# Hybrid two-attention transformer layer with top-4 routed mixture-of-experts feed-forward

A Trainium2 kernel in raw Bass, and a series of changes to it. Each change is traced through the code, then its result is given.

The kernel normalises 256 tokens, projects them through ten weight chunks, runs eight stick-breaking heads and eight softmax heads with a relative bias, gates and projects the result, and then runs a top-4 mixture of 32 experts and a final norm. All five engines run their own instruction streams, and every dependence between them is a semaphore count. On the vector, scalar and GpSimd engines a helper `link` adds one to a step semaphore and waits for it, which orders an instruction before the next one on the same engine. Weights stream through a ring of twelve slots, first for the chunks and then for the experts, whose loop gathers token rows with one-hot matmuls, applies SwiGLU, and scatters the results into banks 0 to 3. When an expert has more than 64 tokens, `more_passes` repeats the expert loop with the slot numbers shifted by 64.

## The inputs

The reference program's inputs, by name, type and shape:

~~~text
x: float32 [1, 256, 1024]
norm_mix_g: float32 [1, 1024]
w_in: float32 [1, 1024, 5120]
w_proj_sb: float32 [1, 512, 1024]
w_proj_moba: float32 [1, 512, 1024]
w_out: float32 [1, 1024, 1024]
rel_bias: float32 [32, 8]
norm_ffn_g: float32 [1, 1024]
w_router: float32 [1, 1024, 32]
b_router: float32 [1, 32]
w_gate_up: float32 [1, 32, 1024, 2048]
b_gate_up: float32 [1, 32, 2048]
w_down: float32 [1, 32, 1024, 1024]
b_down: float32 [1, 32, 1024]
norm_final_g: float32 [1024]
~~~

## The kernel

This version passes the check below. Parts that the changes do not touch are left out, as marked.

~~~python
from contextlib import ExitStack
import numpy as np
import concourse.bass as bass
from concourse import mybir
ALU = mybir.AluOpType
ACT = mybir.ActivationFunctionType
F32 = mybir.dt.float32
BF16 = mybir.dt.bfloat16
I32 = mybir.dt.int32
U32 = mybir.dt.uint32
AX_X = mybir.AxisListType.X
P = 128
HEAD_DIM = 64
REL_MAX_DIST = 128
TOP_K = 4
SWIGLU_LIMIT = 7.0
SWIGLU_ALPHA = 1.702
RMS_EPS = 1e-6
MASKED = -1.0e30
SLOTS = 64
def bucket_rows(buckets, width):
    dist = np.arange(width) - (P - 1)
    n = np.maximum(dist, 0)
    exact = buckets // 2
    ratio = np.log(np.maximum(n, 1).astype(np.float64) / exact) / np.log(REL_MAX_DIST / exact)
    large = np.minimum(exact + (ratio * (buckets - exact) + 1e-9).astype(np.int64), buckets - 1)
    bucket = np.where(n < exact, n, large)
    rows = (np.arange(buckets)[:, None] == bucket[None, :]) & (dist >= 0)[None, :]
    return rows.astype(np.float32)
def hybrid_layer(nc, x, norm_mix_g, w_in, w_proj_sb, w_proj_moba, w_out, rel_bias, norm_ffn_g,
                 w_router, b_router, w_gate_up, b_gate_up, w_down, b_down, norm_final_g,
                 bucket_onehot, out):
    D = x.shape[2]
    T = x.shape[1]
    NT = T // P
    KD = D // P
    HSB = w_proj_sb.shape[1] // HEAD_DIM
    HMB = w_proj_moba.shape[1] // HEAD_DIM
    NH = HSB + HMB
    HALF = D // 2
    E = w_router.shape[2]
    BUCKETS = rel_bias.shape[0]
    UW = bucket_onehot.shape[1]
    SCALE = HEAD_DIM ** -0.5
    RING = 12
    SLOT = 2 * D
    CH = 512
    NCH = w_in.shape[2] // CH
    TRI = 3 * P
    assert NT == 2 and KD == 8 and HSB == 8 and HMB == 8 and NCH == 10 and E == 32 and CH == HALF
    Q_SB, K_SB, V_SB, Q_MB, K_MB, V_MB = range(6)
# ... lines 52 to 65 left out
    NU = len(units)
    PLACE = {c: c % 6 for c in range(NCH)}
    LAST_UNIT = {c: max(n for n, u in enumerate(units) if u[1] == c) for c in range(NCH)}
    ctx = ExitStack()
    with ctx:
        def sb(name, shape, dt=F32):
            return ctx.enter_context(nc.sbuf_tensor(name, shape, dt))
        def sem(name):
            return ctx.enter_context(nc.semaphore(name))
        bank = [ctx.enter_context(nc.psum_tensor(f"bank{i}", [P, 512], F32)) for i in range(8)]
# ... lines 76 to 102 left out
        expert_sel = sb("expert_sel", [3 * E, SLOTS], BF16)
        grow = sb("grow", [2 * KD, P])
        gcol = sb("gcol", [P, 2 * KD])
        stat = sb("stat", [P, 64])
        rel_sb = sb("rel_sb", [BUCKETS, HMB])
        b_rout = sb("b_rout", [E, 1])
        mx = sb("mx", [P, 2, 2])
        nmx = sb("nmx", [P, 2, 2])
        rs = sb("rs", [P, 2, 2])
        rr = sb("rr", [P, 2, 2])
        rout = sb("rout", [P, NT, E])
        sel = sb("sel", [P, NT, E])
        selb = sb("selb", [P, NT, E], BF16)
        gate_w = sb("gate_w", [P, NT, E])
        pick = sb("pick", [P, NT, E])
        rank = sb("rank", [P, NT, E + 1])
        gate_p = sb("gate_p", [P, NT, E + 1])
        eno = sb("eno", [P, E])
        top = sb("top", [P, NT, 8])
        topi = sb("topi", [P, NT, 8], U32)
        topf = sb("topf", [P, NT, 8])
        topp = sb("topp", [P, NT, 8])
        cnt_i = sb("cnt_i", [P, 1], I32)
        cnt_f = sb("cnt_f", [P, 1])
        pieces = [qkT[:, 4 * i:4 * i + 4, :].bitcast(BF16).rearrange("p a b -> p (a b)")
                  .rearrange("p (t d) -> p t d", t=NT) for i in range(3)]
        gate_t = gates[:, 0, 0:CH]
        sig_t = gates[:, 0, CH:2 * CH]
        up_t = gates[:, 0, 2 * CH:3 * CH]
        h_t = gates[:, 0, 3 * CH:4 * CH]
        y_t = gates[:, 1, 0:CH]
        xeT = gates[:, 1, CH:2 * CH].rearrange("p (k s) -> p k s", k=KD)
        hT = gates[:, 1, 2 * CH:3 * CH].rearrange("p (c s) -> p c s", c=4)
        gateT = yT[0:E, 0, :]
        hot_sb = att_w[0:BUCKETS, 0, :]
        u_sb = att_e[0:HMB, 0, :]
        logitT = yT[0:E, 1, :]
        bdown_sb = bias[0:E, 0:4, :].rearrange("p a b -> p (a b)")
        res2 = values[:, :, :]
        u_dram = nc.dram_tensor("u_scratch", (HMB, UW), F32, kind="Internal").ap()
        def chunk_w(c):
            u = PLACE[c]
            return ring[:, 2 * u:2 * u + 2, :].rearrange("p a b -> p (a b)").rearrange("p (k n) -> p k n", k=KD)
        def flat(u0, u1):
            return ring[:, 2 * u0:2 * u1, :].rearrange("p a b -> p (a b)")
        wp_sb = flat(4, 5).rearrange("p (k n) -> p k n", k=4)
        wp_mb = flat(5, 6).rearrange("p (k n) -> p k n", k=4)
        wo_sb = flat(0, 2).rearrange("p (k n) -> p k n", k=KD)
        x_in = sem("x_in")
        small_in = sem("small_in")
        late_in = sem("late_in")
        chunk_in = [sem(f"chunk_in{c}") for c in range(NCH)]
        proj_in = sem("proj_in")
        wout_in = sem("wout_in")
        slot_in = [sem(f"slot_in{s}") for s in range(RING)]
        consts = sem("consts")
        consts2 = sem("consts2")
        gcol_ps = sem("gcol_ps")
        gcol_rd = sem("gcol_rd")
        u_ps = sem("u_ps")
        u_rd = sem("u_rd")
        u_out = sem("u_out")
        bias_in = sem("bias_in")
        ssq = sem("ssq")
        rms_var = sem("rms_var")
        rms_std = sem("rms_std")
        scaled_rd = sem("scaled_rd")
        trans_ps = sem("trans_ps")
        cols_rd = sem("cols_rd")
        unit_ps = sem("unit_ps")
        unit_rd = sem("unit_rd")
        z_ps = sem("z_ps")
        ln_rd = sem("ln_rd")
        softplus = sem("softplus")
        keep_rd = sem("keep_rd")
        mid_ps = sem("mid_ps")
        weight_raw = sem("weight_raw")
        weights_rd = sem("weights_rd")
        probT_rd = sem("probT_rd")
        score_rd = sem("score_rd")
        prob_raw = sem("prob_raw")
        prob_rd = sem("prob_rd")
        pv_ps = sem("pv_ps")
        pv_rd = sem("pv_rd")
        sigm_rd = sem("sigm_rd")
# ... lines 188 to 212 left out
        hT_rd = sem("hT_rd")
        gT_ps = sem("gT_ps")
        gT_rd = sem("gT_rd")
        y_rd = sem("y_rd")
        scattered = sem("scattered")
# ... lines 218 to 222 left out
        out_rd = sem("out_rd")
        out_done = sem("out_done")
        block = ctx.enter_context(nc.Block())
        def more_passes(eng, body):
            eng.wait_ge(count_rd, 1)
            largest = eng.value_load(cnt_i[0:1, 0:1], min_val=0, max_val=T)
            with eng.Fori(1, T // SLOTS) as r:
                with eng.If(largest > r * SLOTS):
                    body(r)
        @block.sync
        def _(sp):
            xt = x[0].rearrange("(t p) d -> p t d", p=P)
            def load_chunk(c):
                sp.dma_start(chunk_w(c), w_in[0].rearrange("(k p) n -> p k n", p=P)[:, :, c * CH:(c + 1) * CH]
                             ).then_inc(chunk_in[c], 16)
            sp.dma_start(resid[:, :, :], xt).then_inc(x_in, 16)
            for c in range(6):
                load_chunk(c)
            for c in range(6, NCH):
                sp.wait_ge(unit_ps, LAST_UNIT[c - 6] + 1)
                load_chunk(c)
            for c, w, src in ((4, wp_sb, w_proj_sb), (5, wp_mb, w_proj_moba)):
                sp.wait_ge(unit_ps, LAST_UNIT[c] + 1)
                sp.dma_start(w, src[0].rearrange("(k p) n -> p k n", p=P)).then_inc(proj_in, 16)
            sp.wait_ge(unit_ps, LAST_UNIT[7] + 1)
            sp.dma_start(wo_sb, w_out[0].rearrange("(k p) n -> p k n", p=P)).then_inc(wout_in, 16)
            gu = w_gate_up[0].rearrange("e (k p) n -> e k p n", p=P)
            dn = w_down[0].rearrange("e (k c p) n -> e k p c n", p=P, c=2)
            def load_slot(e, s):
                if s < KD:
                    src = gu[e, s] if isinstance(e, int) else gu[bass.ds(e, 1), s].rearrange("o p n -> p (o n)")
                    sp.dma_start(ring[:, s, :], src).then_inc(slot_in[s], 16)
                else:
                    dst = ring[:, s, :].rearrange("p (c n) -> p c n", c=2)
                    src = (dn[e, s - KD] if isinstance(e, int)
                           else dn[bass.ds(e, 1), s - KD].rearrange("o p c n -> p (o c) n"))
                    sp.dma_start(dst, src).then_inc(slot_in[s], 16)
            for s in (4, 5, 6, 7):
                if s == 4:
                    sp.wait_ge(unit_ps, LAST_UNIT[9] + 1)
                load_slot(0, s)
            sp.wait_ge(out_ps, 8)
            for s in (8, 9, 10, 11):
                load_slot(0, s)
            sp.wait_ge(out_ps, 12)
            for s in (0, 1, 2, 3):
                load_slot(0, s)
            def experts(e0, done):
                with sp.Fori(e0, E) as e:
                    for s in range(RING):
                        sp.wait_ge(slot_used, (e + done) * RING + (s + 1 - RING))
                        load_slot(e, s)
            experts(1, 0)
            more_passes(sp, lambda r: experts(0, r * E))
            sp.wait_ge(out_rd, 1)
            sp.dma_start(out[0].rearrange("(t p) d -> p t d", p=P)[:, 0, :], scaled[:, 0, :]).then_inc(out_done, 16)
            sp.wait_ge(out_rd, 2)
            sp.dma_start(out[0].rearrange("(t p) d -> p t d", p=P)[:, 1, :], scaled[:, 1, :]).then_inc(out_done, 16)
            sp.wait_ge(out_done, 32)
        @block.gpsimd
        def _(pool):
            steps = [0]
            def link(ins):
                steps[0] += 1
                ins.then_inc(pool_step, 1)
                pool.wait_ge(pool_step, steps[0])
            link(nc.gpsimd.memset(ident[:, :], 0.0))
            nc.gpsimd.affine_select(out=ident[:, :], in_=ident[:, :], compare_op=ALU.not_equal, fill=1.0, base=0,
                                    pattern=[[-1, P]], channel_multiplier=1).then_inc(consts, 1)
            nc.gpsimd.memset(neg_one[:, :], -1.0).then_inc(consts, 1)
            link(nc.gpsimd.memset(neg_tri[:, :], -1.0))
            nc.gpsimd.affine_select(out=neg_tri[:, :], in_=neg_tri[:, :], compare_op=ALU.is_ge, fill=0.0, base=0,
                                    pattern=[[-1, P]], channel_multiplier=1).then_inc(consts, 1)
            nc.gpsimd.memset(ones_bf[:, :], 1.0).then_inc(consts2, 1)
# ... lines 297 to 310 left out
            def diagonal(t):
                return t.rearrange("p (b c) -> p b c", b=3)[:, 0:3:2, :]
            def mask(t, ready):
                nc.gpsimd.affine_select(out=diagonal(t), in_=diagonal(t), compare_op=ALU.is_gt, fill=0.0, base=0,
                                        pattern=[[0, 2], [1, P]], channel_multiplier=-1).then_inc(ready, 1)
            for s in range(HSB + 1):
# ... lines 317 to 319 left out
                if s >= 1:
                    pool.wait_ge(weight_raw, s)
                    mask(att_w[:, (s - 1) % 2, :], weights_rd)
            def experts(done, r):
                base = 0 if r is None else r * (E + 1)
                with pool.Fori(0, E) as e:
                    pool.wait_ge(gathered, e + (base + 1))
                    nc.gpsimd.tensor_copy(expert_sel[:, :], expert_row[:, bass.ds(e, 1)].to_broadcast([3 * E, SLOTS])
                                          ).then_inc(sel_rd, 1)
# ... lines 329 to 331 left out
        def _(act):
            steps = [0]
            def link(ins):
                steps[0] += 1
                ins.then_inc(act_step, 1)
                act.wait_ge(act_step, steps[0])
            act.dma_start(grow[0:KD, :], norm_mix_g[0].rearrange("(k p) -> k p", p=P)).then_inc(small_in, 16)
            act.dma_start(grow[KD:2 * KD, :], norm_ffn_g[0].rearrange("(k p) -> k p", p=P)).then_inc(small_in, 16)
            act.dma_start(rel_sb[:, :], rel_bias).then_inc(small_in, 16)
            act.dma_start(hot_sb[:, :], bucket_onehot).then_inc(small_in, 16)
            for a in range(3):
                act.dma_start(gates[a * E:(a + 1) * E, 0, :], b_gate_up[0]).then_inc(late_in, 16)
# ... lines 344 to 347 left out
            def squares(t, col):
                nc.scalar.activation(scaled[:, t, :], resid[:, t, :], ACT.Square,
                                     accum_out=stat[:, col + t:col + t + 1]).then_inc(ssq, 1)
            act.wait_ge(x_in, 16)
            for t in range(NT):
                squares(t, 0)
            act.wait_ge(rms_var, 1)
            nc.scalar.activation(stat[:, 4:6], stat[:, 2:4], ACT.Sqrt).then_inc(rms_std, 1)
            act.wait_ge(u_rd, 1)
            act.dma_start(u_dram, u_sb[:, :]).then_inc(u_out, 16)
# ... lines 358 to 377 left out
            for s in range(NH + 1):
                if s < HSB:
# ... lines 380 to 383 left out
                    link(nc.scalar.activation(att_e[:, s % 2, :], att_a[:, s % 2, :], ACT.Exp, scale=-1.0))
                    nc.scalar.activation(att_e[:, s % 2, :], att_e[:, s % 2, :], ACT.Ln, bias=1.0).then_inc(ln_rd, 1)
                elif s < NH:
                    b = s % 2
# ... lines 388 to 408 left out
            act.wait_ge(pv_ps, NH)
            act.dma_start(bdown_sb, b_down[0]).then_inc(late_in, 16)
            for t in range(NT):
                act.wait_ge(hres_rd, 2 * (t + 1))
                act.wait_ge(trans_ps, 2 * KD)
                squares(t, 8)
            act.wait_ge(rms_var, 2)
            nc.scalar.activation(stat[:, 12:14], stat[:, 10:12], ACT.Sqrt).then_inc(rms_std, 1)
            act.wait_ge(logit_ps, 1)
            act.wait_ge(late_in, 16 * 7)
            nc.scalar.activation(logitT, bank[0][0:E, 0:T], ACT.Identity, bias=b_rout[:, 0:1]).then_inc(logit_rd, 1)
            act.wait_ge(scaled_rd, 4)
            nc.scalar.activation(pieces[0], scaled[:, :, :], ACT.Copy).then_inc(piece_rd, 1)
            act.wait_ge(top_rd, 1)
            for t in range(NT):
                nc.scalar.activation(topp[:, t, 0:TOP_K], top[:, t, 0:TOP_K], ACT.Exp, bias=stat[:, 16 + t:17 + t],
                                     accum_out=stat[:, 18 + t:19 + t]).then_inc(pexp, 1)
            act.wait_ge(gateT_ps, 1)
            nc.scalar.activation(gateT, bank[1][0:E, 0:T], ACT.Copy).then_inc(gateT_rd, 1)
# ... lines 428 to 430 left out
            nc.scalar.activation(pieces[2], res2, ACT.Copy).then_inc(piece_rd, 1)
            def experts(done):
                with act.Fori(0, E) as e:
                    act.wait_ge(gate_rd, e + (done + 1))
                    nc.scalar.activation(sig_t, gate_t, ACT.Sigmoid, scale=SWIGLU_ALPHA).then_inc(sig_rd, 1)
                    act.wait_ge(hT_ps, e + (done + 1))
                    nc.scalar.activation(hT[:, :, :], bank[6][:, :].rearrange("p (c s) -> p c s", c=4), ACT.Copy
                                         ).then_inc(hT_rd, 1)
                    act.wait_ge(gT_ps, e + (done + 1))
                    nc.scalar.activation(scatter_w[:, :, :], bank[4][:, 0:T].rearrange("p (t s) -> p t s", t=NT),
                                         ACT.Copy).then_inc(gT_rd, 1)
                    act.wait_ge(slot_used, (e + (done + 1)) * RING)
                    nc.scalar.activation(y_t, bank[6][:, :], ACT.Copy).then_inc(y_rd, 1)
            experts(0)
# ... lines 445 to 448 left out
            act.wait_ge(rms_var, 3)
            nc.scalar.activation(stat[:, 24:26], stat[:, 22:24], ACT.Sqrt).then_inc(rms_std, 1)
        @block.vector
        def _(dve):
            steps = [0]
            V = nc.vector
            def link(ins):
                steps[0] += 1
                ins.then_inc(dve_step, 1)
                dve.wait_ge(dve_step, steps[0])
            def variance(col, n):
                dve.wait_ge(ssq, 2 * n)
                V.tensor_scalar(stat[:, col + 2:col + 4], stat[:, col:col + 2], 1.0 / D, RMS_EPS, ALU.mult, ALU.add
                                ).then_inc(rms_var, 1)
                dve.wait_ge(rms_std, n)
                link(V.reciprocal(stat[:, col + 6:col + 8], stat[:, col + 4:col + 6]))
            def scale_rows(col):
                for t in range(NT):
                    V.tensor_scalar(scaled[:, t, :], resid[:, t, :], stat[:, col + 6 + t:col + 7 + t], None, ALU.mult
                                    ).then_inc(scaled_rd, 1)
            def columns(n0, g0):
                for k in range(KD):
                    dve.wait_ge(trans_ps, n0 + 2 * (k // 2) + 2)
                    V.tensor_scalar(colsT[:, k, :], bank[2 + k // 2][:, (k % 2) * T:(k % 2) * T + T],
                                    gcol[:, g0 + k:g0 + k + 1], None, ALU.mult).then_inc(cols_rd, 1)
            dve.wait_ge(gcol_ps, 1)
            link(V.tensor_copy(gcol[:, :], bank[6][:, 0:2 * KD]))
# ... lines 476 to 491 left out
            for s in range(NH + 2):
                b = s % 2
                if s < HSB:
# ... lines 495 to 499 left out
                    V.scalar_tensor_tensor(out=att_s[:, b, :], in0=z, scalar=0.0, in1=att_e[:, b, :], op0=ALU.max,
                                           op1=ALU.add).then_inc(softplus, 1)
                elif s < NH:
                    h = s - HSB
                    z = bank[2 + s % 3]
                    dve.wait_ge(z_ps, s + 1)
                    dve.wait_ge(mid_ps, s - 1)
                    V.tensor_tensor(att_s[:, b, 0:P], z[:, 0:P], bias[:, h, P - 1::-1], ALU.add)
                    link(V.tensor_tensor(att_s[:, b, P:TRI], z[:, P:TRI], bias[:, h, ::-1], ALU.add))
                    V.reduce_max(mx[:, b, 0:1], att_s[:, b, 0:P], AX_X)
                    link(V.reduce_max(mx[:, b, 1:2], att_s[:, b, P:TRI], AX_X))
                    V.tensor_scalar(nmx[:, b, :], mx[:, b, :], -1.0, None, ALU.mult).then_inc(score_rd, 1)
                    dve.wait_ge(prob_raw, 2 * (h + 1))
                    link(V.reciprocal(rr[:, b, :], rs[:, b, :]))
                    for q, (c0, c1) in enumerate(((0, P), (P, TRI))):
                        V.tensor_scalar(att_s[:, b, c0:c1], att_s[:, b, c0:c1], rr[:, b, q:q + 1], None, ALU.mult
                                        ).then_inc(prob_rd, 1)
                h = s - 2
# ... lines 518 to 520 left out
                    V.tensor_copy(yT[:, pair, :], bank[5 + 2 * (pair % 2)][:, 0:T]).then_inc(pv_rd, 1)
            dve.wait_ge(sigm_rd, NT)
            for m in range(2):
                for t in range(NT):
                    for c in range(2):
                        n = 4 * m + 2 * t + c
                        dve.wait_ge(out_ps, n + 1)
                        g = gates[:, t, m * D + c * CH:m * D + (c + 1) * CH]
                        link(V.tensor_tensor(g, g, bank[n % 4][:, :], ALU.mult))
                        if m == 0:
                            V.tensor_copy(stat[:, 60:61], stat[:, 6:7]).then_inc(merged, 1)
                        else:
                            V.tensor_tensor(scaled[:, t, c * CH:(c + 1) * CH], gates[:, t, c * CH:(c + 1) * CH], g,
                                            ALU.add).then_inc(merged, 1)
            for k in range(KD):
                dve.wait_ge(trans_ps, KD + 2 * (k // 2) + 2)
                V.tensor_copy(colsT[:, k, :], bank[4 + (k // 2) % 4][:, (k % 2) * T:(k % 2) * T + T]
                              ).then_inc(cols_rd, 1)
            for t in range(NT):
                for c in range(2):
                    dve.wait_ge(out_ps, 8 + 2 * t + c + 1)
                    part = resid[:, t, c * CH:(c + 1) * CH]
                    V.tensor_tensor(part, part, bank[2 * t + c][:, :], ALU.add).then_inc(hres_rd, 1)
            variance(8, 2)
            scale_rows(8)
            for k in range(KD):
                dve.wait_ge(trans_ps, 2 * KD + 2 * (k // 2) + 2)
                V.tensor_scalar(colsT[:, k, :], bank[4 + k // 2][:, (k % 2) * T:(k % 2) * T + T],
                                gcol[:, KD + k:KD + k + 1], None, ALU.mult).then_inc(cols_rd, 1)
            dve.wait_ge(logit2_ps, 1)
            link(V.tensor_copy(rout[:, :, :], bank[1][:, 0:NT * E].rearrange("p (t e) -> p t e", t=NT)))
            for t in range(NT):
                link(V.max(out=top[:, t, :], in_=rout[:, t, :]))
                link(V.max_index(out=topi[:, t, :], in_max=top[:, t, :], in_values=rout[:, t, :]))
            V.tensor_scalar(stat[:, 16:18], top[:, :, 0:1].rearrange("p t o -> p (t o)"), -1.0, None, ALU.mult
                            ).then_inc(top_rd, 1)
            dve.wait_ge(consts2, 4)
            link(V.tensor_copy(topf[:, :, :], topi[:, :, :]))
            dve.wait_ge(pexp, 2)
            link(V.reciprocal(stat[:, 34:36], stat[:, 18:20]))
            for t in range(NT):
                link(V.tensor_scalar(topp[:, t, 0:TOP_K], topp[:, t, 0:TOP_K], stat[:, 34 + t:35 + t], None,
                                     ALU.mult))
            for j in range(TOP_K):
                for t in range(NT):
                    where = (sel if j == 0 else pick)[:, t, :]
                    link(V.tensor_scalar(where, eno[:, :], topf[:, t, j:j + 1], None, ALU.is_equal))
                    if j == 0:
                        link(V.tensor_scalar(gate_w[:, t, :], where, topp[:, t, 0:1], None, ALU.mult))
                    else:
                        link(V.tensor_tensor(sel[:, t, :], sel[:, t, :], where, ALU.add))
                        link(V.scalar_tensor_tensor(out=gate_w[:, t, :], in0=where, scalar=topp[:, t, j:j + 1],
                                                    in1=gate_w[:, t, :], op0=ALU.mult, op1=ALU.add))
            link(V.memset(gate_p[:, :, :], 0.0))
            V.tensor_copy(selb[:, :, :], sel[:, :, :]).then_inc(routed, 1)
            link(V.memset(rank[:, :, :], -1.0))
            link(V.tensor_copy(gate_p[:, :, 0:E], gate_w[:, :, :]))
            dve.wait_ge(rank_ps, 1)
            ranks = bank[2][:, 0:NT * E].rearrange("p (t e) -> p t e", t=NT)
            link(V.scalar_tensor_tensor(out=pick[:, :, :], in0=ranks, scalar=1.0, in1=sel[:, :, :], op0=ALU.add,
                                        op1=ALU.mult))
            link(V.tensor_scalar(rank[:, :, 0:E], pick[:, :, :], -1.0, None, ALU.add))
            link(V.reduce_max(cnt_f[:, :], bank[2][:, NT * E:NT * E + E], AX_X))
            V.tensor_copy(cnt_i[:, :], cnt_f[:, :]).then_inc(count_rd, 1)
            dve.wait_ge(piece_rd, 1)
            V.tensor_tensor(res2, scaled[:, :, :], pieces[0], ALU.subtract).then_inc(piece_d, 1)
            dve.wait_ge(piece_rd, 2)
            V.tensor_tensor(res2, res2, pieces[1], ALU.subtract).then_inc(piece_d, 1)
            per_pass = 33
            def one_hots(col):
                return V.tensor_tensor(onehot[:, :, :], slot_no[:, :, 0:SLOTS],
                                       rank[:, :, bass.ds(col, 1)].to_broadcast([P, NT, SLOTS]), ALU.is_equal)
            def take(bank7):
                return V.tensor_tensor(xeT, bank7.rearrange("p (k s) -> p k s", k=KD),
                                       gcol[:, KD:2 * KD].rearrange("p (k o) -> p k o", o=1)
                                       .to_broadcast([P, KD, SLOTS]), ALU.mult)
            def experts(done, r):
                base = 0 if r is None else r * per_pass
                passes = 0 if r is None else r
                if r is not None:
                    dve.wait_ge(scattered, r)
                    V.tensor_scalar(slot_no[:, :, :], slot_no[:, :, :], float(SLOTS), None, ALU.add
                                    ).then_inc(pass_base, 1)
                    dve.wait_ge(pass_base, r)
                V.memset(y_t, 0.0).then_inc(y_rd, 1)
                V.memset(scatter_w[:, :, :], 0.0).then_inc(gT_rd, 1)
                one_hots(0).then_inc(onehot_rd, 1)
                dve.wait_ge(gathered, base + 1)
                take(bank[7][:, :]).then_inc(xe_rd, 1)
                with dve.Fori(0, E) as e:
                    dve.wait_ge(gathered, e + (base + 1))
                    one_hots(e + 1).then_inc(onehot_rd, 1)
                    V.tensor_tensor(onehot_w[:, :, :], slot_no[:, :, :],
                                    rank[:, :, bass.ds(e, 1)].to_broadcast([P, NT, P]), ALU.is_equal
                                    ).then_inc(pass_step, 1)
                    dve.wait_ge(pass_step, e * 3 + (done * 3 + 1))
                    dve.wait_ge(gT_ps, e + done)
                    V.tensor_tensor(onehot_g[:, :, :], onehot_w[:, :, :],
                                    gate_p[:, :, bass.ds(e, 1)].to_broadcast([P, NT, P]), ALU.mult
                                    ).then_inc(weighted_rd, 1)
                    dve.wait_ge(slot_used, (e + done) * RING + KD)
                    V.tensor_scalar(gate_t, bank[4][:, :], SWIGLU_LIMIT, None, ALU.min).then_inc(gate_rd, 1)
                    V.tensor_scalar(up_t, bank[5][:, :], SWIGLU_LIMIT, -SWIGLU_LIMIT, ALU.min, ALU.max
                                    ).then_inc(pass_step, 1)
                    dve.wait_ge(sig_rd, e + (done + 1))
                    V.tensor_tensor(sig_t, sig_t, gate_t, ALU.mult).then_inc(pass_step, 1)
                    dve.wait_ge(pass_step, e * 3 + (done * 3 + 3))
                    V.scalar_tensor_tensor(out=h_t, in0=up_t, scalar=1.0, in1=sig_t, op0=ALU.add, op1=ALU.mult
                                           ).then_inc(h_rd, 1)
                    dve.wait_ge(gathered, e + (base + 2))
                    take(bank[7][:, :]).then_inc(xe_rd, 1)
                dve.wait_ge(scattered, passes + 1)
                V.tensor_copy(stat[:, 62:63], stat[:, 6:7])
            experts(0, None)
            more_passes(dve, lambda r: experts(r * E, r))
            for t in range(NT):
                for c in range(2):
                    part = resid[:, t, c * CH:(c + 1) * CH]
                    ins = V.tensor_tensor(part, part, bank[2 * t + c][:, :], ALU.add)
                ins.then_inc(hres_rd, 1)
            variance(20, 3)
            for t in range(NT):
                V.scalar_tensor_tensor(out=scaled[:, t, :], in0=resid[:, t, :], scalar=stat[:, 26 + t:27 + t],
                                       in1=gfin[:, :], op0=ALU.mult, op1=ALU.mult).then_inc(out_rd, 1)
        @block.tensor
        def _(pe):
            mm = nc.tensor.matmul
            tp = nc.tensor.transpose
            pe.wait_ge(consts, 3)
            pe.wait_ge(small_in, 64)
            tp(bank[6][:, 0:2 * KD], grow[:, :], ident[0:2 * KD, 0:2 * KD]).then_inc(gcol_ps, 1)
            mm(bank[7][0:HMB, 0:UW], rel_sb[:, :], hot_sb[:, :], start=True, stop=True).then_inc(u_ps, 1)
            def transposes(first_bank):
                for k in range(KD):
                    for t in range(NT):
                        c0 = (k % 2) * T + t * P
                        ins = tp(bank[first_bank + k // 2][:, c0:c0 + P], scaled[:, t, k * P:(k + 1) * P], ident[:, :])
                    ins.then_inc(trans_ps, 1)
            pe.wait_ge(scaled_rd, 2)
            transposes(2)
            pe.wait_ge(cols_rd, KD)
            def unit(u):
                kind, c, j = units[u]
                pe.wait_ge(chunk_in[c], 16)
                if u >= 2:
                    pe.wait_ge(unit_rd, u - 1)
                w = chunk_w(c)
                for k in range(KD):
                    if kind == "T":
                        ins = mm(bank[u % 2][:, 0:T], w[:, k, j * P:(j + 1) * P], colsT[:, k, :], start=k == 0,
                                 stop=k == KD - 1)
                    else:
                        ins = mm(bank[u % 2][:, :], colsT[:, k, j * P:(j + 1) * P], w[:, k, :], start=k == 0,
                                 stop=k == KD - 1)
                ins.then_inc(unit_ps, 1)
# ... lines 676 to 755 left out
            for t in range(NT):
                for c in range(2):
# ... lines 758 to 760 left out
                    ins.then_inc(out_ps, 1)
            pe.wait_ge(scaled_rd, 4)
            transposes(4)
            pe.wait_ge(late_in, 16 * 7)
# ... lines 765 to 791 left out
            def gather(count):
                pe.wait_ge(onehot_rd, count)
                for k in range(KD):
                    for i in range(3):
                        for t in range(NT):
                            n = i * NT + t
                            ins = mm(bank[7][:, k * SLOTS:(k + 1) * SLOTS], pieces[i][:, t, k * P:(k + 1) * P],
                                     onehot[:, t, :], start=n == 0, stop=n == 3 * NT - 1)
                ins.then_inc(gathered, 1)
            def scatter():
                for t in range(NT):
                    for c in range(2):
                        r = slice(SLOTS * c, SLOTS * (c + 1))
                        ins = mm(bank[2 * t + c][:, :], scatter_w[r, t, :], y_t[r, :], start=False, stop=True,
                                 skip_group_check=True)
                return ins
            def experts(done, r):
                base = 0 if r is None else r * 33
                gather(base + 1)
                with pe.Fori(0, E) as e:
                    pe.wait_ge(sel_rd, e + (done + 1))
                    pe.wait_ge(xe_rd, e + (base + 1))
                    pe.wait_ge(gT_rd, e + (base + 1))
                    for i in range(2):
                        for c in range(2):
                            mm(bank[4 + i][SLOTS * c:SLOTS * (c + 1), :], expert_sel[:, :],
                               bgu[:, i * D + c * CH:i * D + (c + 1) * CH], start=True, stop=False)
                    for k in range(KD):
                        pe.wait_ge(slot_in[k], e * 16 + (done * 16 + 16))
                        for i in range(2):
                            for c in range(2):
                                ins = mm(bank[4 + i][SLOTS * c:SLOTS * (c + 1), :], xeT[:, k, :],
                                         ring[:, k, i * D + c * CH:i * D + (c + 1) * CH], start=False,
                                         stop=k == KD - 1)
                        ins.then_inc(slot_used, 1)
                    gather(e + (base + 2))
                    pe.wait_ge(h_rd, e + (done + 1))
                    pe.wait_ge(y_rd, e + (base + 1))
                    for c in range(4):
                        ins = tp(bank[6][:, c * P:(c + 1) * P], h_t[:, c * P:(c + 1) * P], ident[:, :])
                    ins.then_inc(hT_ps, 1)
                    scatter()
                    pe.wait_ge(weighted_rd, e + (done + 1))
                    for t in range(NT):
                        ins = tp(bank[4][:, t * P:(t + 1) * P], onehot_g[:, t, :], ident[:, :])
                    ins.then_inc(gT_ps, 1)
                    pe.wait_ge(hT_rd, e + (done + 1))
                    for s in range(4):
                        pe.wait_ge(slot_in[KD + s], e * 16 + (done * 16 + 16))
                        for j in range(2):
                            k = 2 * s + j
                            rows = hT[:, k % 4, SLOTS * (k // 4):SLOTS * (k // 4) + SLOTS]
                            for c in range(2):
                                ins = mm(bank[6][SLOTS * c:SLOTS * (c + 1), :], rows,
                                         ring[:, KD + s, j * D + c * CH:j * D + (c + 1) * CH], start=k == 0,
                                         stop=k == KD - 1)
                        ins.then_inc(slot_used, 1)
                pe.wait_ge(y_rd, base + 33)
                pe.wait_ge(gT_rd, base + 33)
                scatter().then_inc(scattered, 1)
            experts(0, None)
            more_passes(pe, lambda r: experts(r * E, r))
_INS = ['x', 'norm_mix_g', 'w_in', 'w_proj_sb', 'w_proj_moba', 'w_out', 'rel_bias', 'norm_ffn_g', 'w_router',
        'b_router', 'w_gate_up', 'b_gate_up', 'w_down', 'b_down', 'norm_final_g']
def kernel(**inputs):
# ... lines 857 to 862 left out
    for name, a in held.items():
        arrays[f"in_{name}_dram"] = a
        args.append(nc.dram_tensor(f"in_{name}_dram", a.shape, mybir.dt.from_np(a.dtype), kind="ExternalInput").ap())
    out = nc.dram_tensor("out_0_dram", (1, 256, 1024), F32, kind="ExternalOutput").ap()
# ... lines 867 to 870 left out
~~~

## The check

Each version is built for the chip and then run in the instruction-level simulator with its race detector on. The run must end, and the outputs must be finite and agree with the reference within bounds. A version can fail by a data race (a PSUM bank conflict among them), a semaphore race, a deadlock, NaN or inf, wrong values, a read of memory that it has not written, or a refusal by the build. The simulator fills memory that was never written with NaN and refuses most reads of bytes that still belong to an earlier tile.

## Change 1, to the kernel above

~~~diff
--- before.py
+++ after.py
@@ -559,8 +559,9 @@
             dve.wait_ge(pexp, 2)
             link(V.reciprocal(stat[:, 34:36], stat[:, 18:20]))
             for t in range(NT):
-                link(V.tensor_scalar(topp[:, t, 0:TOP_K], topp[:, t, 0:TOP_K], stat[:, 34 + t:35 + t], None,
-                                     ALU.mult))
+                last = V.tensor_scalar(topp[:, t, 0:TOP_K], topp[:, t, 0:TOP_K], stat[:, 34 + t:35 + t], None,
+                                       ALU.mult)
+            link(last)
             for j in range(TOP_K):
                 for t in range(NT):
                     where = (sel if j == 0 else pick)[:, t, :]
@@ -568,10 +569,10 @@
                     if j == 0:
                         link(V.tensor_scalar(gate_w[:, t, :], where, topp[:, t, 0:1], None, ALU.mult))
                     else:
-                        link(V.tensor_tensor(sel[:, t, :], sel[:, t, :], where, ALU.add))
+                        V.tensor_tensor(sel[:, t, :], sel[:, t, :], where, ALU.add)
                         link(V.scalar_tensor_tensor(out=gate_w[:, t, :], in0=where, scalar=topp[:, t, j:j + 1],
                                                     in1=gate_w[:, t, :], op0=ALU.mult, op1=ALU.add))
-            link(V.memset(gate_p[:, :, :], 0.0))
+            V.memset(gate_p[:, :, :], 0.0)
             V.tensor_copy(selb[:, :, :], sel[:, :, :]).then_inc(routed, 1)
             link(V.memset(rank[:, :, :], -1.0))
             link(V.tensor_copy(gate_p[:, :, 0:E], gate_w[:, :, :]))
~~~

The change drops the per-instruction waits after the first `topp` scaling, after each accumulation into `sel`, and after the `gate_p` memset, leaving later `link` calls to wait. Two things are to be checked: whether every unlinked write to `topp` and `sel` is complete before its next reader starts, and whether the `gate_p` memset is complete before `gate_w` is copied into `gate_p[:, :, 0:E]`.

The two scalings write `topp[:, 0, 0:TOP_K]` and `topp[:, 1, 0:TOP_K]`, and `last` ends as the second. `link(last)` waits for it before the first reader of `topp` is issued. The Trainium skill's page on PSUM states that VectorE's queue is strict FIFO, so the completed second scaling covers the first. Each of the six additions into `sel` (j from 1 to 3, two tiles) is followed directly by a linked `scalar_tensor_tensor`, which touches only `pick`, `topp` and `gate_w`. Its wait covers the addition in front of it. The next `is_equal` into `pick`, the next addition into `sel` and the copy into `selb` all stand behind such a wait.

After the `gate_p` memset come the copy into `selb` and `link(V.memset(rank[:, :, :], -1.0))`. Neither touches `gate_p`. The wait on the `rank` memset covers the `gate_p` memset, and only then is `link(V.tensor_copy(gate_p[:, :, 0:E], gate_w[:, :, :]))` issued. The two overlapping writes to `gate_p` keep their order, and `gate_w` was itself linked.

Verdict: it passes the check.

Result: the version passed the check.

## Change 2, to the kernel above

~~~diff
--- before.py
+++ after.py
@@ -137,7 +137,7 @@
         hot_sb = att_w[0:BUCKETS, 0, :]
         u_sb = att_e[0:HMB, 0, :]
         logitT = yT[0:E, 1, :]
-        bdown_sb = bias[0:E, 0:4, :].rearrange("p a b -> p (a b)")
+        bdown_sb = values[0:E, 0, :]
         res2 = values[:, :, :]
         u_dram = nc.dram_tensor("u_scratch", (HMB, UW), F32, kind="Internal").ap()
         def chunk_w(c):
~~~

The change moves `bdown_sb` from the storage of `bias` to `values[0:E, 0, :]`, which `res2` also names. Two things are to be checked: whether the wait on `pv_ps` puts the `b_down` load after every read of the old contents of `values`, and whether every matmul that reads `bdown_sb` is complete before the vector engine first writes `res2`.

`act.wait_ge(pv_ps, NH)` stands directly in front of `act.dma_start(bdown_sb, b_down[0])`, with NH = 8 + 8 = 16 heads. Matmuls complete in program order, so the count of 16 puts the load behind the last head's product. The old contents are not disturbed.

`res2` is all of `values`, so `V.tensor_tensor(res2, scaled[:, :, :], pieces[0], ALU.subtract)` overwrites partitions 0 to 31 of row 0, where `b_down` now lies. In front of it the vector engine waits for `rank_ps` at 1 and then for `piece_rd` at 1. The scalar engine raises `piece_rd` to 1 before it copies `gateT`, the expert-row partner of `bdown_sb`.

`rank_ps` does not cover the matmuls either. `ranks` lie in `bank[2]`, one of the banks `bank[2 * t + c]` to which `scatter()` adds with `start=False`. The bias product can enter that bank only after the rank reads that end in `count_rd`. The subtraction is the very next vector instruction and waits for none of these matmuls. The tensor engine's read of `values` and this write are unordered, and residues can replace `b_down`.

Verdict: it fails with a data race.

Result: the version failed with a data race.

~~~text
RaceCondition: Single-core race (core 0)
READ(values) without proper synchronization with prior op WRITE(values) which is DVE instruction #182, but this READ is only synchronized with DVE instructions through #181.
Prior Instruction I-1111 : DVE TensorTensor wait:S[piece_rd]>=1 out=[dt.float32@values_set:[[2048, 128], [1, 2048]]] in=[dt.float32@scaled_set:[[2048, 128], [1, 2048]], dt.bfloat16@qkT_set:[[8192, 128], [1, 2048]]] op=AluOpType.subtract  update:S[piece_d]++1
Current Instruction I-1917 :  PE Matmult wait:S[count_rd]>=1 out=[dt.float32@bank0_set:[[512, 128], [1, 512]]] in=[dt.float32@values_set:[[2048, 32], [1, 512]], dt.float32@yT_set:[[2048, 32], [1, 128]]] start_tensor_calc=True stop_tensor_calc=True tile_size=(32, 128) tile_position=(0, 0) 
~~~

## Change 3, on top of change 1

~~~diff
--- before.py
+++ after.py
@@ -137,7 +137,7 @@
         hot_sb = att_w[0:BUCKETS, 0, :]
         u_sb = att_e[0:HMB, 0, :]
         logitT = yT[0:E, 1, :]
-        bdown_sb = bias[0:E, 0:4, :].rearrange("p a b -> p (a b)")
+        bdown_sb = values[0:E, 0, :]
         res2 = values[:, :, :]
         u_dram = nc.dram_tensor("u_scratch", (HMB, UW), F32, kind="Internal").ap()
         def chunk_w(c):
~~~

The change places `bdown_sb` in `values[0:E, 0, :]` instead of `bias`, so that it shares bytes with `res2`. Two things are to be checked: whether the tensor engine's reads of `bdown_sb` are ordered before the subtraction that writes `res2`, and whether the last attention read of `values` is ordered before the `b_down` DMA by `pv_ps`.

The first writer of `res2` is `V.tensor_tensor(res2, scaled[:, :, :], pieces[0], ALU.subtract)`, which covers every partition and both rows of `values`, `values[0:E, 0, :]` included. It is issued right after the copy that raises `count_rd`, behind `dve.wait_ge(piece_rd, 1)` only. That count comes from the scalar engine's copy into `pieces[0]`, which precedes its copy into `gateT`, so it says nothing about a product of `gateT` with `bdown_sb`.

The last tensor-engine count that the vector engine awaited is `rank_ps`. At that point `bank[2]` still holds `ranks`. `scatter()` adds to `bank[2 * t + c]` with `start=False`, so the bias term must already stand in banks 0 to 3, and it cannot enter bank 2 before the reads for `cnt_f` are done. The matmul therefore follows `count_rd`, as the subtraction does, with no wait between the two. The waits already dropped in the version it starts from touch none of these counts.

The load itself is issued behind `act.wait_ge(pv_ps, NH)` at 16, after the last head, so that place holds. The tensor engine's read of `values` races with the subtraction.

Verdict: it fails with a data race.

Result: the version failed with a data race.

~~~text
RaceCondition: Single-core race (core 0)
READ(values) without proper synchronization with prior op WRITE(values) which is DVE instruction #182, but this READ is only synchronized with DVE instructions through #181.
Prior Instruction I-1103 : DVE TensorTensor wait:S[piece_rd]>=1 out=[dt.float32@values_set:[[2048, 128], [1, 2048]]] in=[dt.float32@scaled_set:[[2048, 128], [1, 2048]], dt.bfloat16@qkT_set:[[8192, 128], [1, 2048]]] op=AluOpType.subtract  update:S[piece_d]++1
Current Instruction I-1909 :  PE Matmult wait:S[count_rd]>=1 out=[dt.float32@bank0_set:[[512, 128], [1, 512]]] in=[dt.float32@values_set:[[2048, 32], [1, 512]], dt.float32@yT_set:[[2048, 32], [1, 128]]] start_tensor_calc=True stop_tensor_calc=True tile_size=(32, 128) tile_position=(0, 0) 
~~~

## Change 4, on top of change 1

~~~diff
--- before.py
+++ after.py
@@ -137,7 +137,7 @@
         hot_sb = att_w[0:BUCKETS, 0, :]
         u_sb = att_e[0:HMB, 0, :]
         logitT = yT[0:E, 1, :]
-        bdown_sb = bias[0:E, 0:4, :].rearrange("p a b -> p (a b)")
+        bdown_sb = values[0:E, 0, :]
         res2 = values[:, :, :]
         u_dram = nc.dram_tensor("u_scratch", (HMB, UW), F32, kind="Internal").ap()
         def chunk_w(c):
@@ -551,7 +551,7 @@
             link(V.tensor_copy(rout[:, :, :], bank[1][:, 0:NT * E].rearrange("p (t e) -> p t e", t=NT)))
             for t in range(NT):
                 link(V.max(out=top[:, t, :], in_=rout[:, t, :]))
-                link(V.max_index(out=topi[:, t, :], in_max=top[:, t, :], in_values=rout[:, t, :]))
+                V.max_index(out=topi[:, t, :], in_max=top[:, t, :], in_values=rout[:, t, :])
             V.tensor_scalar(stat[:, 16:18], top[:, :, 0:1].rearrange("p t o -> p (t o)"), -1.0, None, ALU.mult
                             ).then_inc(top_rd, 1)
             dve.wait_ge(consts2, 4)
~~~

The change moves `bdown_sb` into `values[0:E, 0, :]`, which `res2` also covers, and drops the wait after each `V.max_index`. Two things are to be checked: whether both `topi` writes are complete before `V.tensor_copy` reads `topi` into `topf`, and whether the matmuls that read `bdown_sb` are complete before `res2` is written.

`V.max_index` for tile 0 is followed by `link(V.max(...))` for tile 1, whose wait covers it because the vector queue is a strict FIFO. `V.max_index` for tile 1 writes `topi[:, 1, :]` and is followed by the `tensor_scalar` into `stat[:, 16:18]`, which raises `top_rd`. The vector engine waits for neither. Its next wait, `dve.wait_ge(consts2, 4)`, counts GpSimd work. Then `link(V.tensor_copy(topf[:, :, :], topi[:, :, :]))` reads both tiles, while the newest vector count awaited is that of tile 1's `V.max`. The read of `topi` is therefore not ordered after its second write, which is a data race.

The Trainium skill's page on VectorE says that program order does not make such a read safe, but also that one intervening vector operation removed the staleness on trn2. The `tensor_scalar` stands between, so the check's rule is broken here rather than a measured behaviour of the chip.

The second place fails too. The subtraction into `res2` waits only for `piece_rd` at 1 and overwrites `bdown_sb` without waiting for its matmuls. It comes later on the vector queue than the `topf` copy, so the `topi` race is met first.

Verdict: it fails with a data race.

Result: the version failed with a data race.

~~~text
RaceCondition: Single-core race (core 0)
READ(topi) without proper synchronization with prior op WRITE(topi) which is DVE instruction #146, but this READ is only synchronized with DVE instructions through #145.
Prior Instruction I-1037 : DVE MaxIndex wait:S[dve_step]>=44 out=[dt.uint32@topi_set+8:[[16, 128], [1, 8]]] in=[dt.float32@top_set+8:[[16, 128], [1, 8]], dt.float32@rout_set+32:[[64, 128], [1, 32]]] 
Current Instruction I-1040 : DVE TensorCopy wait:S[consts2]>=4 out=[dt.float32@topf_set:[[16, 128], [1, 16]]] in=[dt.uint32@topi_set:[[16, 128], [1, 16]]]  update:S[dve_step]++1
~~~

## Change 5, to the kernel above

~~~diff
--- before.py
+++ after.py
@@ -568,10 +568,10 @@
                     if j == 0:
                         link(V.tensor_scalar(gate_w[:, t, :], where, topp[:, t, 0:1], None, ALU.mult))
                     else:
-                        link(V.tensor_tensor(sel[:, t, :], sel[:, t, :], where, ALU.add))
+                        V.tensor_tensor(sel[:, t, :], sel[:, t, :], where, ALU.add)
                         link(V.scalar_tensor_tensor(out=gate_w[:, t, :], in0=where, scalar=topp[:, t, j:j + 1],
                                                     in1=gate_w[:, t, :], op0=ALU.mult, op1=ALU.add))
-            link(V.memset(gate_p[:, :, :], 0.0))
+            V.memset(gate_p[:, :, :], 0.0)
             V.tensor_copy(selb[:, :, :], sel[:, :, :]).then_inc(routed, 1)
             link(V.memset(rank[:, :, :], -1.0))
             link(V.tensor_copy(gate_p[:, :, 0:E], gate_w[:, :, :]))
@@ -638,7 +638,7 @@
                     part = resid[:, t, c * CH:(c + 1) * CH]
                     ins = V.tensor_tensor(part, part, bank[2 * t + c][:, :], ALU.add)
                 ins.then_inc(hres_rd, 1)
-            variance(20, 3)
+            variance(20, 5 - 1)
             for t in range(NT):
                 V.scalar_tensor_tensor(out=scaled[:, t, :], in0=resid[:, t, :], scalar=stat[:, 26 + t:27 + t],
                                        in1=gfin[:, :], op0=ALU.mult, op1=ALU.mult).then_inc(out_rd, 1)
@@ -656,7 +656,7 @@
                         c0 = (k % 2) * T + t * P
                         ins = tp(bank[first_bank + k // 2][:, c0:c0 + P], scaled[:, t, k * P:(k + 1) * P], ident[:, :])
                     ins.then_inc(trans_ps, 1)
-            pe.wait_ge(scaled_rd, 2)
+            pe.wait_ge(ssq, 4)
             transposes(2)
             pe.wait_ge(cols_rd, KD)
             def unit(u):
~~~

The change unlinks the `sel` additions and the `gate_p` memset, calls the last `variance` with 4, and makes the tensor engine wait for `ssq` at 4 before `transposes(2)`. Two things are to be checked: whether `ssq` can reach 4 without work that follows `transposes(2)`, and whether `ssq` and `rms_std` reach the 8 and 4 that the last `variance` awaits.

`ssq` gets its first two increments from `squares(t, 0)`, behind `act.wait_ge(x_in, 16)`. Increments 3 and 4 come from `squares(t, 8)`. In front of these the scalar engine waits for `pv_ps` at NH = 16, for `hres_rd` at 2 and 4, and for `trans_ps` at `2 * KD` = 16. `trans_ps` rises by 8 per call of `transposes`, and the first call is `transposes(2)`, which now stands behind `pe.wait_ge(ssq, 4)`. The head products and the `out_ps` matmuls that `hres_rd` needs follow it on the tensor engine as well.

The circle closes at once. The tensor engine holds with `ssq` at 2 and wants 4, and the scalar engine cannot add the other two while `pv_ps` and `trans_ps` stand at 0. No printed line outside `squares` raises `ssq`, and the third pair comes later still, so the kernel deadlocks before the first projection.

The last `variance` is a second fault. It wants 8 of `ssq`, which gets two per norm and 6 in all, and 4 of `rms_std`, which three `Sqrt` activations raise to 3. It lies after the experts, so the tensor engine's wait is met first. The unlinked routing lines are never reached either.

Verdict: it deadlocks.

Result: the version deadlocked.

~~~text
DeadlockException: Deadlock detected!
simulate(): machine quiescent with 61 timeline(s) still parked — deadlock:
  core 0 I-1281: parked on DeviceAcquire { device: Engine { engine: PE, component: WAIT_STAGE }, role: OTHER, parts: DeviceParts { mask: 65535, mode: 0 } }
  core 0 I-1281: parked on SemWait { wait: SyncWait { sync_type: semaphore, id: 135, ant_name: Some("ssq"), wait_mode: sem_ge_imm, wait_value: Some(4), wait_reg: None }, receive_overhead_ns: 29 }
  core 0 I-1282: parked on DeviceAcquire { device: Engine { engine: PE, component: WAIT_STAGE }, role: OTHER, parts: DeviceParts { mask: 65535, mode: 0 } }
  core 0 I-1283: parked on DeviceAcquire { device: Engine { engine: PE, component: WAIT_STAGE }, role: OTHER, parts: DeviceParts { mask: 65535, mode: 0 } }
[cut]
~~~

## Change 6, to the kernel above

~~~diff
--- before.py
+++ after.py
@@ -630,7 +630,6 @@
                     dve.wait_ge(gathered, e + (base + 2))
                     take(bank[7][:, :]).then_inc(xe_rd, 1)
                 dve.wait_ge(scattered, passes + 1)
-                V.tensor_copy(stat[:, 62:63], stat[:, 6:7])
             experts(0, None)
             more_passes(dve, lambda r: experts(r * E, r))
             for t in range(NT):
@@ -638,7 +637,7 @@
                     part = resid[:, t, c * CH:(c + 1) * CH]
                     ins = V.tensor_tensor(part, part, bank[2 * t + c][:, :], ALU.add)
                 ins.then_inc(hres_rd, 1)
-            variance(20, 3)
+            variance(20, 5 - 1)
             for t in range(NT):
                 V.scalar_tensor_tensor(out=scaled[:, t, :], in0=resid[:, t, :], scalar=stat[:, 26 + t:27 + t],
                                        in1=gfin[:, :], op0=ALU.mult, op1=ALU.mult).then_inc(out_rd, 1)
@@ -656,7 +655,7 @@
                         c0 = (k % 2) * T + t * P
                         ins = tp(bank[first_bank + k // 2][:, c0:c0 + P], scaled[:, t, k * P:(k + 1) * P], ident[:, :])
                     ins.then_inc(trans_ps, 1)
-            pe.wait_ge(scaled_rd, 2)
+            pe.wait_ge(ssq, 4)
             transposes(2)
             pe.wait_ge(cols_rd, KD)
             def unit(u):
~~~

The change removes the copy into `stat[:, 62:63]`, calls the last `variance` with 4, and replaces the tensor engine's first `scaled_rd` wait with one for `ssq` at 4. Two things are to be checked: whether `ssq` and `rms_std` reach 8 and 4 for the last `variance`, and whether `ssq` can reach 4 without work that follows `transposes(2)`.

`squares` raises `ssq` once per call, for NT = 2 tiles in each of three norms, which makes 6. `variance(20, 5 - 1)` waits for `2 * n` = 8. `rms_std` is raised by three `Sqrt` activations, and the call wants 4. Neither count can be reached, so the last `variance` would stall. The dropped copy wrote `stat[:, 62:63]`, which no printed line reads, so it carried no value.

The tensor engine does not get that far. `pe.wait_ge(ssq, 4)` now stands in front of `transposes(2)`. At that point `squares(t, 0)` has raised `ssq` to 2. The next two increments come from `squares(t, 8)`, and the scalar engine reaches them only after `act.wait_ge(pv_ps, NH)` with NH = 16 and `act.wait_ge(trans_ps, 2 * KD)` with 16.

`transposes(2)` supplies the first 8 counts of `trans_ps`, and every head's product follows it on the same engine. The tensor engine waits for the scalar engine's third and fourth `Square` sums, and these wait for tensor work behind that very wait. `ssq` stays at 2. The kernel deadlocks here, long before the last `variance` is issued.

Verdict: it deadlocks.

Result: the version deadlocked.

~~~text
DeadlockException: Deadlock detected!
simulate(): machine quiescent with 61 timeline(s) still parked — deadlock:
  core 0 I-1286: parked on DeviceAcquire { device: Engine { engine: PE, component: WAIT_STAGE }, role: OTHER, parts: DeviceParts { mask: 65535, mode: 0 } }
  core 0 I-1286: parked on SemWait { wait: SyncWait { sync_type: semaphore, id: 135, ant_name: Some("ssq"), wait_mode: sem_ge_imm, wait_value: Some(4), wait_reg: None }, receive_overhead_ns: 29 }
  core 0 I-1287: parked on DeviceAcquire { device: Engine { engine: PE, component: WAIT_STAGE }, role: OTHER, parts: DeviceParts { mask: 65535, mode: 0 } }
  core 0 I-1288: parked on DeviceAcquire { device: Engine { engine: PE, component: WAIT_STAGE }, role: OTHER, parts: DeviceParts { mask: 65535, mode: 0 } }
[cut]
~~~

## Change 7, to the kernel above

~~~diff
--- before.py
+++ after.py
@@ -614,7 +614,7 @@
                                     rank[:, :, bass.ds(e, 1)].to_broadcast([P, NT, P]), ALU.is_equal
                                     ).then_inc(pass_step, 1)
                     dve.wait_ge(pass_step, e * 3 + (done * 3 + 1))
-                    dve.wait_ge(gT_ps, e + done)
+                    dve.wait_ge(gT_rd, e + (base + 1))
                     V.tensor_tensor(onehot_g[:, :, :], onehot_w[:, :, :],
                                     gate_p[:, :, bass.ds(e, 1)].to_broadcast([P, NT, P]), ALU.mult
                                     ).then_inc(weighted_rd, 1)
~~~

The change replaces the vector engine's wait on `gT_ps` before writing `onehot_g` with a wait on `gT_rd` at `e + (base + 1)`. Two things are to be checked: whether that count implies that the previous transposes of `onehot_g` are complete in every pass, and whether the scalar engine can raise `gT_rd` that far without anything the vector engine issues after the wait.

Each pass raises `gT_rd` 33 times: once by the vector engine's memset of `scatter_w` and once per expert by the scalar engine's copy from `bank[4]`. In pass r, `base` is 33r and `done` is 32r. Before iteration e writes `onehot_g`, earlier passes give 33r, this memset gives 1, and copies 0 to e - 1 give e. The copy of iteration e needs `gT_ps` at e + done + 1, whose transposes need the `weighted_rd` that follows this wait. So e + (base + 1) is the most that can have arrived, and all of it is needed. Copy e - 1 had waited for `gT_ps` at e + done, so the transposes that read the old `onehot_g` are complete. For e = 0 every copy of the earlier passes is included.

Copy e - 1 needs `gate_rd` and `hT_ps` at e + done, and `gT_ps` at e + done. Behind these stand `onehot_rd` at base + e + 1, and `h_rd` and `weighted_rd` at e + done. The vector engine issued all of them by the end of iteration e - 1. No condition leads back to iteration e, so the wait always ends.

Verdict: it passes the check.

Result: the version passed the check.

## Change 8, to the kernel above

~~~diff
--- before.py
+++ after.py
@@ -568,10 +568,10 @@
                     if j == 0:
                         link(V.tensor_scalar(gate_w[:, t, :], where, topp[:, t, 0:1], None, ALU.mult))
                     else:
-                        link(V.tensor_tensor(sel[:, t, :], sel[:, t, :], where, ALU.add))
+                        V.tensor_tensor(sel[:, t, :], sel[:, t, :], where, ALU.add)
                         link(V.scalar_tensor_tensor(out=gate_w[:, t, :], in0=where, scalar=topp[:, t, j:j + 1],
                                                     in1=gate_w[:, t, :], op0=ALU.mult, op1=ALU.add))
-            link(V.memset(gate_p[:, :, :], 0.0))
+            V.memset(gate_p[:, :, :], 0.0)
             V.tensor_copy(selb[:, :, :], sel[:, :, :]).then_inc(routed, 1)
             link(V.memset(rank[:, :, :], -1.0))
             link(V.tensor_copy(gate_p[:, :, 0:E], gate_w[:, :, :]))
~~~

The change drops the waits after each addition into `sel` and after the memset of `gate_p`. Two things are to be checked: whether each addition into `sel` is complete before `pick` is overwritten and before `sel` is next read, `selb`'s copy included, and whether the memset of `gate_p` is complete before `gate_w` is copied over part of it.

The six additions into `sel` run for j = 1 to 3 and two tiles. Each reads `where`, here `pick[:, t, :]`, and is followed directly by the linked `scalar_tensor_tensor` into `gate_w[:, t, :]`. That instruction reads `where`, `topp` and `gate_w` and touches no byte of `sel`, so it needs nothing from the addition. The vector queue is a strict FIFO, and the wait on this later instruction covers the addition in front of it. Only then is the next `is_equal` issued, which may overwrite `pick`. The next addition to the same tile of `sel` is more than one such wait away. The last addition, j = 3 and tile 1, is covered by the last `link` of the loop, which stands before `V.tensor_copy(selb[:, :, :], sel[:, :, :])`.

Between the memset of `gate_p` and the copy of `gate_w` lie the copy into `selb` and `link(V.memset(rank[:, :, :], -1.0))`. Both leave `gate_p` alone. The wait for the `rank` memset covers the earlier memset in the same queue, so `gate_p[:, :, 0:E]` receives `gate_w` over finished zeros.

Verdict: it passes the check.

Result: the version passed the check.
